# A change to a kernel

A Trainium2 kernel in Tile. Each change is traced through the code before it is run; then its result is given, and at the end why.

## The inputs

From the reference program:

~~~python
D_MODEL = 1024
BATCH = 1
SEQ = 256
DEPTH = 1
CHUNK = 64
MIX_WIDTH = D_MODEL
GLA_HEADS = 4
GLA_DV = (MIX_WIDTH // 2) // GLA_HEADS
GLA_DK = GLA_DV // 2
GLA_GATE_RANK = 16
GLA_GATE_NORM = 16.0
RET_HEADS = 4
RET_DV = (MIX_WIDTH // 2) // RET_HEADS
RET_DK = RET_DV // 2
ROPE_BASE = 10000.0
N_EXPERTS = 32
TOP_K = 4
D_FF = D_MODEL
SWIGLU_ALPHA = 1.702
SWIGLU_LIMIT = 7.0
MOE_BLOCK = 256
LN_EPS = 1e-5
MAX_STREAM_OFFSET = 4096
DEEPNORM_ALPHA = (2.0 * DEPTH) ** 0.25
DEEPNORM_BETA = (8.0 * DEPTH) ** -0.25
PROJ_SIZES = (GLA_HEADS * GLA_DK, GLA_HEADS * GLA_DK, GLA_HEADS * GLA_DV, GLA_HEADS * GLA_DV, GLA_GATE_RANK,
              RET_HEADS * RET_DK, RET_HEADS * RET_DK, RET_HEADS * RET_DV, RET_HEADS * RET_DV)
PROJ_WIDTH = sum(PROJ_SIZES)
VALUE_BLOCKS = (2, 7)
kernel_name = 'hybrid_gla_retention_moe_deepnorm'
_first_inputs = setup_inputs
_narrow_inputs = setup_inputs
~~~

The reference program's inputs, by name, type and shape:

~~~text
x: float32 [1, 256, 1024]
positions: int32 [1, 256]
ln_in_g: float32 [1024]
ln_in_b: float32 [1024]
w_in: float32 [1, 1024, 3088]
gla_gate_w: float32 [1, 16, 256]
gla_gate_b: float32 [1, 256]
gla_norm_g: float32 [1, 128]
ret_norm_g: float32 [1, 512]
ret_norm_b: float32 [1, 512]
w_out: float32 [1, 1024, 1024]
ln1_g: float32 [1, 1024]
ln1_b: float32 [1, 1024]
router_w: float32 [1, 1024, 32]
router_b: float32 [1, 32]
moe_w1: float32 [1, 32, 1024, 2048]
moe_b1: float32 [1, 32, 2048]
moe_w2: float32 [1, 32, 1024, 1024]
moe_b2: float32 [1, 32, 1024]
ln2_g: float32 [1, 1024]
ln2_b: float32 [1, 1024]
~~~

## The kernel

This version passes the check below. Parts that the changes do not touch are left out, as marked.

~~~python
import math
from contextlib import ExitStack
import numpy as np
import concourse.bass as bass
import concourse.tile as tile
from concourse import mybir
from concourse.bass import ds
from concourse.masks import make_identity
from concourse._compat import with_exitstack
F32 = mybir.dt.float32
F32R = mybir.dt.float32r
I32 = mybir.dt.int32
U8 = mybir.dt.uint8
AF = mybir.ActivationFunctionType
ALU = mybir.AluOpType
AX = mybir.AxisListType
P = 128
D = 1024
S = 256
KC = D // P
NT = S // P
CH = 64
NCH = S // CH
E = 32
CAP = 64
EPS = 1e-5
ALPHA = 2.0 ** 0.25
BIG = 3.0e38
SIGM = "sigmoid_and_others"
WARM = (12, 24, 5)
WARM2 = 10
NS = 20
WH, WL = 3, 2
TRIG = "trig_and_small"
EXPLN = "natural_log_exp_and_others"
GIN, BIN, G1, B1, G2, B2, RG, RB, GG, IVF, SGN, NROW = 0, 8, 16, 24, 32, 40, 48, 52, 56, 57, 58, 59
@with_exitstack
def tile_layer(ctx: ExitStack, tc: tile.TileContext, x, positions, rows_d, bc_d, gate_d, w_in, wglr_d,
               w_out, rw_d, router_b, bias_d, moe_w1, moe_w2, out):
    nc = tc.nc
    V, A, G, T = nc.vector, nc.scalar, nc.gpsimd, nc.tensor
    def pool(stack, name, bufs=1, **kw):
        return stack.enter_context(tc.tile_pool(name=name, bufs=bufs, **kw))
    const = pool(ctx, "const")
    slots_pool = pool(ctx, "slots")
    psum = pool(ctx, "psum", bufs=2, space=bass.MemoryType.PSUM)
    late = ctx.enter_context(ExitStack())
    hl = pool(late, "hl", side="right")
    def bank(tag, name):
        return psum.tile([P, 512], F32, tag=tag, name=name, bufs=4 if tag == "h" else 2)
    def slot(i, name, dt=F32):
        if i == NS + 1:
            return pair_room(name, dt)
        if i == NS:
            return const.tile([P, 2048], dt, tag="tokA", name=name)
        return slots_pool.tile([P, 2048], dt, tag=f"s{i}", name=name)
    def pair_room(name, dt=F32):
        return mp.tile([P, 2056], dt, tag="ay", name=name)[:, 0:2048]
    def cut(tl, sizes, kinds):
        res_, at = [], 0
        for n, kd in zip(sizes, kinds):
            v = tl[:, at:at + n]
            at += n
            res_.append(v if kd is None else v.rearrange(kd[0], **kd[1]))
        assert at <= 2048
        return res_
    CT = ("p (c t) -> p c t", dict(c=2))
    def granule(i, src, k, n, name):
        g = slot(i, name).rearrange("p (k n) -> p k n", k=k)
        nc.sync.dma_start(g, src.rearrange("(k p) n -> p k n", p=P))
        return g
    def preload(table, after):
        with tc.issue_after(after.ins):
            A.preload_act_table_set(table)
    xt = const.tile([P, NT, D], F32, name="xt", tag="tokA")
# ... lines 76 to 89 left out
    def w_cols(c0, name, sl):
        return [granule(sl[kh], wi[kh * 512:(kh + 1) * 512, c0:c0 + 512], 4, 512, f"{name}{kh}") for kh in range(2)]
# ... lines 92 to 98 left out
    ident = const.tile([P, P], F32, name="ident")
# ... lines 100 to 108 left out
    up = const.tile([P, P], U8, name="up")
    G.tensor_copy(up, upf)
    ones = const.tile([P, P], F32, name="ones")
# ... lines 112 to 116 left out
    seats = const.tile([P, CAP], F32, name="seats")
    G.iota(seats, pattern=[[1, CAP]], base=1, channel_multiplier=0, allow_small_or_imprecise_dtypes=True)
    sel = const.tile([P, E], F32, name="sel")
# ... lines 120 to 123 left out
    lx = const.tile([P, NT, E + 4], F32, name="lx")
    G.memset(lx[:, :, E:], BIG)
    warm = bank("y", "warm")
    def keep_warm(n, after=None, src=None):
        with tc.issue_after(after.ins) if after else ExitStack():
            for _ in range(n):
                last = T.transpose(warm[:, 0:P], ident if src is None else src, ident)
        return last
    keep_warm(WARM[1], keep_warm(WARM[0]), xt[:, 0, 0:P])
    def small(name, n, tag, dt=F32):
        return const.tile([P, n], dt, name=name, tag=f"{tag}{n}", bufs=2)
    def newton(y, w, ve, vh=None):
        if vh is not None:
            V.scalar_tensor_tensor(w, y, vh, y, op0=ALU.mult, op1=ALU.mult)
        else:
            V.tensor_mul(w, y, y)
            V.scalar_tensor_tensor(w, w, -0.5, ve, op0=ALU.mult, op1=ALU.mult)
        return V.scalar_tensor_tensor(y, w, 1.5, y, op0=ALU.add, op1=ALU.mult)
    rstd_exp = []
    def rstd_act(var, name, after=None):
        vh, y, w = (small(name + q, 1, q) for q in ("_v", "_y", "_w"))
        V.tensor_scalar(vh, var, -0.5, -0.5 * EPS, op0=ALU.mult, op1=ALU.add)
        A.activation(y, vh, AF.Ln, scale=-2.0)
        rstd_exp.append(A.activation(y, y, AF.Exp, scale=-0.5))
        with tc.issue_after(after().ins) if after else ExitStack():
            newton(y, w, None, vh)
        return y
    def rstd_dve(var, n, name):
        ve, y, w = (small(name + q, n, q) for q in ("_v", "_y", "_w"))
        V.tensor_scalar(ve, var, EPS, None, op0=ALU.add)
        V.tensor_scalar(y.bitcast(I32), ve.bitcast(I32), -0.5, 1597463007.0, op0=ALU.mult, op1=ALU.add)
        for _ in range(3):
            newton(y, w, ve)
        return y
    def stats_tiles(name):
        return (const.tile([P, 2, 6], F32, name=name + "_st", tag="lnst", bufs=2),
                const.tile([P, 2], F32, name=name + "_mv", tag="lnmv", bufs=2))
    highs, lows = [], []
    def split(src, k, n, name, into=None, eng=V):
        if into is None:
            into = (hl.tile([P, 512], F32R, name=name + "_h", tag="wh", bufs=WH),
                    hl.tile([P, 512], F32R, name=name + "_l", tag="wl", bufs=WL))
        hi, lo = (v[:, 0:k * n].rearrange("p (k n) -> p k n", k=k) for v in into)
        with tc.issue_after(first_h.ins) if len(highs) == 2 else ExitStack():
            highs.append(A.activation(hi, src, AF.Copy))
        lows.append(eng.tensor_sub(lo, src, hi.bitcast(F32)))
        return hi, lo
    hTh, hTl = (slot(i, nm, F32R).rearrange("p (q t k s) -> p q t k s", q=2, t=NT, k=4) for i, nm in ((11, "hTh"), (12, "hTl")))
    res = const.tile([P, NT, D], F32, name="res")
    mvs, rs, lasts = [], [], {}
    def centred(t, q):
        qs = slice(q * 512, (q + 1) * 512)
        with tc.issue_after(lasts["n"].ins) if q else ExitStack():
            return V.scalar_tensor_tensor(res[:, t, qs], xt[:, t, qs], mvs[t][:, 0:1], gb0[:, 0, qs], op0=ALU.subtract, op1=ALU.mult)
# ... lines 178 to 203 left out
    cols = const.tile([P, NROW], F32, name="cols")
    def columns():
        pc = bank("m", "pc")
        with tc.issue_after(lasts["p"].ins):
            T.transpose(pc[:, :NROW], rows[:NROW], ident[:NROW, :NROW])
        A.activation(cols, pc[:, :NROW], AF.Copy)
    def chunk(v, k, t=None):
        return v[:, k // 4, :, k % 4, :] if t is None else v[:, k // 4, t, k % 4, :]
    def proj_T(w, name, early=False):
        ps = [bank("h", f"p_{name}{j}").rearrange("p (c t) -> p c t", c=2) for j in range(2)]
        for kh in range(2):
# ... lines 215 to 233 left out
    logs = hl.tile([P, 2048], F32, name="logs", tag="oTh")
# ... lines 235 to 239 left out
        A.activation(raw, pr, AF.Copy, scale=0.125 if j else 1.0)
# ... lines 241 to 244 left out
    A.activation(gqT, pq, AF.Copy, scale=0.125)
# ... lines 246 to 249 left out
    MAGIC = 12582912.0
# ... lines 251 to 259 left out
        A.activation(sin, ang, AF.Sin, scale=cols[:, SGN:SGN + 1])
# ... lines 261 to 266 left out
    ghl = hl.tile([P, 512], F32R, name="glr_hl", tag="wh", bufs=WH)[:, 0:KC * 48].rearrange("p (k n) -> p k n", k=KC)
# ... lines 268 to 286 left out
    ends, eb, enb, edb = cut(hl.tile([P, 2048], F32, name="decays", tag="oTl"), (2 * NCH, 512, 512, 512),
                             (("p (n s) -> p n s", dict(s=1)), CT, CT, CT))
    V.tensor_scalar(lm, pz, 0.0, None, op0=ALU.min)
    with tc.issue_after(last_sin.ins):
        A.activation(la, pz, AF.Abs)
        A.activation(la, la, AF.Exp, scale=-1.0)
        A.activation(la, la, AF.Ln, bias=1.0)
# ... lines 294 to 309 left out
    def rotate(raw, rot):
        V.tensor_mul(rot, raw, cos[:, None, :].to_broadcast([P, 2, S]))
# ... lines 312 to 321 left out
    def decays():
        V.tensor_copy(ends, b4[:, :, CH - 1:CH])
        V.tensor_sub(edb.rearrange("p c (n s) -> p (c n) s", s=CH), ends.to_broadcast([P, 2 * NCH, CH]), b4)
        A.activation(enb, pb, AF.Exp, scale=-1.0)
        A.activation(eb, pb, AF.Exp)
        last_exp[0] = A.activation(edb, edb, AF.Exp)
    def own_keys():
        V.tensor_mul(kn, gkT, enb)
        A.activation(ka4[:, 1::2, :], kn4[:, 1::2, :], AF.Copy)
    def own_queries():
        V.tensor_mul(qe, gqT, eb)
        A.activation(qx[:, :, 0:CH], qe[:, :, P:P + CH], AF.Copy)
    def end_keys():
        V.tensor_mul(kd, gkT, edb)
        A.activation(ka4[:, 0::2, :], kd4[:, 0::2, :], AF.Copy)
        A.activation(kx[:, :, CH:P], kd[:, :, CH:P], AF.Copy)
    def cross():
        for c in range(2):
            V.tensor_scalar(kx[:, c, 0:CH], kd[:, c, 0:CH], eb[:, c, 2 * CH - 1:2 * CH], None, op0=ALU.mult)
            V.tensor_scalar(qx[:, c, CH:P], qe[:, c, P + CH:S], eb[:, c, 3 * CH - 1:3 * CH], None, op0=ALU.mult)
# ... lines 342 to 352 left out
    his = [bank("m", f"hi{par}").rearrange("p (n c i) -> p n c i", n=2, c=2) for par in range(2)]
    with tc.issue_after(rv_mm.ins):
        for n in range(2):
            s0 = n * P
            for c in range(2):
                for par, r in enumerate(half):
                    T.matmul(los[par][0:CH, n, c, 0:CH], kn[r, c, s0:s0 + CH], qe[r, c, s0:s0 + CH],
                             start=True, stop=True)
                for par, r in enumerate(half):
                    T.matmul(los[par][:, n, c, CH:P], ka[r, c, s0:s0 + P], qe[r, c, s0 + CH:s0 + P],
                             start=True, stop=True)
                for par, r in enumerate(half):
                    T.matmul(his[par][:, n, c, :], ke[r, c, s0:s0 + P], qn[r, c, s0:s0 + P], start=True, stop=True)
    for par in range(2):
        mine = sg[:, 0:2, par:4:2, :]
        lo, hi = los[par], his[par]
        A.activation(mine[0:CH, :, :, 0:CH], lo[0:CH, :, :, 0:CH], AF.Copy)
        A.activation(mine[:, :, :, CH:P], lo[:, :, :, CH:P], AF.Copy)
        for n in range(2):
            for c in range(2):
                V.copy_predicated(mine[:, n, c], up, hi[:, n, c])
    crs = [bank("y", f"cr{par}").rearrange("p (c i) -> p c i", c=4) for par in range(2)]
    for c in range(2):
        for par, r in enumerate(half):
            T.matmul(crs[par][:, c, :], kx[r, c, :], qx[r, c, :], start=True, stop=True)
    for par in range(2):
        A.activation(sg[:, 2, par:4:2, :], crs[par][:, 0:2, :], AF.Copy)
    def mixed(sc, v, name):
        banks = []
        for t in range(NT):
            po = bank("y", f"po_{name}{t}").rearrange("p (h e) -> p h e", h=4)
            for h in range(4):
                e = slice(h * P, (h + 1) * P)
                if t == 0:
                    T.matmul(po[:, h, :], sc[:, 0, h, :], v[:, 0, e], start=True, stop=True)
                else:
                    T.matmul(po[:, h, :], sc[:, 2, h, :], v[:, 0, e], start=True, stop=False)
                    T.matmul(po[:, h, :], sc[:, 1, h, :], v[:, 1, e], start=False, stop=True)
            banks.append(po)
        return banks
    o = const.tile([P, NT, 8, P], F32, name="o", tag="tokA")
    ms = rows[:, 32:40].rearrange("p (t h) -> p t h", t=NT)
    gst = rows[:, 40:88].rearrange("p (t h s) -> p t h s", t=NT, h=4)
    gmv = rows[:, 88:104].rearrange("p (t h s) -> p t h s", t=NT, h=4)
    po = mixed(sg, gv, "gla")
    for t in range(NT):
        for h in range(4):
            A.activation(upf, po[t][:, h, :], AF.Square, accum_out=ms[:, t, h:h + 1])
    ms = ms.rearrange("p t h -> p (t h)")
    V.tensor_scalar(ms, ms, 1.0 / P, None, op0=ALU.mult)
    r = rstd_dve(ms, 8, "rms")
    for t in range(NT):
        for h in range(4):
            if h % 2:
                A.activation(o[:, t, h, :], po[t][:, h, :], AF.Identity, scale=r[:, 4 * t + h:4 * t + h + 1])
            else:
                V.tensor_scalar(o[:, t, h, :], po[t][:, h, :], r[:, 4 * t + h:4 * t + h + 1], None, op0=ALU.mult)
    prs = [bank("y" if h < 2 else "m", f"ps_ret{h}").rearrange("p (b i) -> p b i", b=4) for h in range(4)]
    for c in range(2):
        for par, r in enumerate(half):
            T.matmul(prs[2 * c + par][:, 0:2, :], rotk[r, c, 0:P], rotq[r, c, :], start=True, stop=True)
        for par, r in enumerate(half):
            T.matmul(prs[2 * c + par][:, 2, :], rotk[r, c, P:S], rotq[r, c, P:S], start=True, stop=True)
    for h in range(4):
        V.tensor_mul(sr[:, 0:3:2, h, :], prs[h][:, 0:2, :], dec[:, h, :].rearrange("p (b i) -> p b i", b=2))
        V.tensor_mul(sr[:, 1, h, :], prs[h][:, 2, :], dec[:, h, 0:P])
    po = mixed(sr, rv, "ret")
    for t in range(NT):
        for h in range(4):
            V.bn_stats(gst[:, t, h, :], po[t][:, h, :])
            V.bn_aggr(gmv[:, t, h, :], gst[:, t, h, :])
    r = rstd_dve(gmv[:, :, :, 1].rearrange("p t h -> p (t h)"), 8, "gn")
    for t in range(NT):
        for h in range(4):
            V.tensor_scalar(o[:, t, 4 + h, :], po[t][:, h, :], gmv[:, t, h, 0:1], r[:, 4 * t + h:4 * t + h + 1],
                            op0=ALU.subtract, op1=ALU.mult)
    sl0, sl1, pr0, pr1, rwg, rwb = cut(
        slot(15, "misc2"), (512, 512, 256, 256, 256, 256),
        (None, None, None, None, ("p (k e) -> p k e", dict(k=KC)), ("p (k e) -> p k e", dict(k=KC))))
    nc.sync.dma_start(rwg, rw_d.rearrange("p (k e) -> p k e", k=KC))
    rbt = const.tile([P, E], F32, name="rbt")
    nc.sync.dma_start(rbt, router_b.to_broadcast([P, E]))
    G.tensor_mul(rwb, rwg, cols[:, B1:B1 + KC, None].to_broadcast([P, KC, E]))
    G.tensor_mul(rwg, rwg, cols[:, G1:G1 + KC, None].to_broadcast([P, KC, E]))
    rws = const.tile([P, 2, E], F32, name="rws")
    V.tensor_reduce(rws[:, 0, :], rwg.rearrange("p k e -> p e k"), axis=AX.X, op=ALU.add)
    V.tensor_reduce(rws[:, 1, :], rwb.rearrange("p k e -> p e k"), axis=AX.X, op=ALU.add)
    ncs = const.tile([P, E], F32, name="ncs")
    c0 = const.tile([P, E], F32, name="c0")
# ... lines 442 to 449 left out
    oTh = hl.tile([P, 2048], F32R, name="oTh").rearrange("p (c t) -> p c t", c=8)
    oTl = hl.tile([P, 2048], F32R, name="oTl").rearrange("p (c t) -> p c t", c=8)
    last_sig = None
    for grp, w_g in enumerate((w_gg, w_rg)):
        for hh, pgt in enumerate(proj_T(w_g, f"gate{grp}")):
            pt = bank("m", f"poT{grp}{hh}").rearrange("p (h t) -> p h t", h=2)
            sl = (sl1 if hh else sl0).rearrange("p (c t) -> p c t", c=2)
            last_sig = A.activation(sl, pgt, AF.Sigmoid)
            V.tensor_mul(sl, sl, pgt)
            for h in range(2):
                c = hh * 2 + h
                for t in range(NT):
                    T.transpose(pt[:, h, t * P:(t + 1) * P], o[:, t, grp * 4 + c, :], ident)
                pr_ = pr1 if h else pr0
                if grp == 0:
                    V.scalar_tensor_tensor(pr_, pt[:, h, :], cols[:, GG:GG + 1], sl[:, h, :], op0=ALU.mult, op1=ALU.mult)
                else:
                    A.activation(pr_, pt[:, h, :], AF.Identity, bias=cols[:, RB + c:RB + c + 1], scale=cols[:, RG + c:RG + c + 1])
                    V.tensor_mul(pr_, pr_, sl[:, h, :])
                A.activation(oTh[:, grp * 4 + c, :], pr_, AF.Copy)
                G.tensor_sub(oTl[:, grp * 4 + c, :], pr_, oTh[:, grp * 4 + c, :].bitcast(F32))
    preload(EXPLN, last_sig)
    pm = [[bank("h", f"pm{t}{n}") for n in range(2)] for t in range(NT)]
    def mix_unit(kk, n, parts, t):
        ts = slice(t * P, (t + 1) * P)
        for i, (a, b) in enumerate(((oTh, 0), (oTl, 0), (oTh, 1))):
            mm = T.matmul(pm[t][n], a[:, kk, ts], parts[b][:, 0, :], start=(kk == 0 and i == 0), stop=(kk == 7 and i == 2))
        return mm
    held = {}
    for kk in range(8):
        if kk >= 6:
            sp = cut(slot(3 if kk == 6 else 2, f"w_out{kk}", F32R), (512,) * 4, (None,) * 4)
        for n in range(2):
            parts = split(wo[kk // 2][:, kk % 2:kk % 2 + 1, n * 512:(n + 1) * 512], 1, 512, f"wo{kk}{n}",
                          into=sp[2 * n:2 * n + 2] if kk >= 6 else None)
            if kk < 6:
                for t in range(NT):
                    mix_unit(kk, n, parts, t)
            else:
                held[kk, n] = parts
    mask = const.tile([P, NT, E], F32, name="mask")
    gate = const.tile([P, NT, E], F32, name="gate")
    pos = const.tile([P, NT, E], F32, name="pos")
    top = const.tile([P, NT, 8], F32, name="top")
# ... lines 494 to 496 left out
    chain = [None]
    def in_order(fn):
        with tc.issue_after(chain[0].ins) if chain[0] else ExitStack():
            mm = fn()
        chain[0] = mm or chain[0]
    def stream(t, n, m):
        banks = [bank("h" if t and n else "m", f"ps1T{t}{n}{at}") for at in range(0, 512, m)]
        s1T = sl1 if n else sl0
        tr, rt_ = [], []
        for at in range(0, 512, m):
            cs_ = slice(n * 512 + at, n * 512 + at + m)
            V.scalar_tensor_tensor(res[:, t, cs_], res[:, t, cs_], ALPHA, pm[t][n][:, at:at + m], op0=ALU.mult, op1=ALU.add)
            def turn(at=at, pt=banks[at // m]):
                for k in range(at, at + m, P):
                    last = T.transpose(pt[:, k:k + P], res[:, t, n * 512 + k:n * 512 + k + P], ident)
                done.append(A.activation(s1T[:, at:at + m], pt[:, at:at + m], AF.Copy))
                return last
            def logits(at=at):
                for k in range(at // P, (at + m) // P):
                    last = T.matmul(pls[:, t, :], s1T[:, k * P:(k + 1) * P], rwg[:, 4 * n + k, :],
                                    start=(t == 0 and n == 0 and k == 0), stop=(n == 1 and k == 3), skip_group_check=True)
                return last
            tr.append(turn)
            rt_.append(logits)
        V.bn_stats(ln1[t][0][:, n, :], res[:, t, n * 512:(n + 1) * 512])
        return tr, rt_
    done = []
# ... lines 524 to 537 left out
    def rank(t):
        for j in range(t + 1):
            mm = T.matmul(pk[:, t, :], upto if j == t else ones, mask[:, j, :], start=False, stop=(j == t), skip_group_check=True)
        V.tensor_mul(pos[:, t, :], pk[:, t, :], mask[:, t, :])
        return mm
    def unit(kk, n, t):
        in_order(lambda: mix_unit(kk, n, held[kk, n], t))
    for n in range(2):
        unit(6, n, 0)
        unit(7, n, 0)
    tr0, rt0 = stream(0, 0, 512)
    in_order(tr0[0])
    unit(6, 0, 1)
    tr1, rt1 = stream(0, 1, 512)
    in_order(tr1[0])
    in_order(rt0[0])
    unit(7, 0, 1)
    in_order(rt1[0])
    norm = [route(0)]
    unit(6, 1, 1)
    tr0, rt0 = stream(1, 0, 512)
    in_order(tr0[0])
    unit(7, 1, 1)
    tr1, rt1 = stream(1, 1, 256)
    for fn in (rt0[0], tr1[0], tr1[1], lambda: rank(0), rt1[0], rt1[1]):
        in_order(fn)
    norm.append(route(1))
    for t, (nmr, r) in enumerate(norm):
        with tc.issue_after(done[2 if t == 0 else 4].ins):
            A.activation(res[:, t, :], res[:, t, :], AF.Identity, bias=nmr, scale=r)
    late.close()
    mp = pool(ctx, "mp", side="right", reuse_waits="tile")
    bt = mp.tile([P, 3, 512], F32R, name="bt")
    def load_biases():
        for a in range(3):
            bs = mp.tile([P, 512], F32, name=f"bs{a}", tag="glu", bufs=2)
            for j in range(2):
                q = 2 * a + j
                src = bias_d[32 * (q % 4):32 * (q % 4) + 32, q // 4 * 512:q // 4 * 512 + 512]
                for r0 in (64 * j, 64 * j + 32):
                    with tc.issue_after(chain[0].ins):
                        nc.sync.dma_start(bs[r0:r0 + 32], src)
            with tc.issue_after(lasts["xa"].ins):
                A.activation(bt[:, a, :], bs, AF.Copy)
            for r0 in (32, 96):
                V.tensor_sub(bt[r0:r0 + 32, a, :], bs[r0:r0 + 32], bt[r0:r0 + 32, a, :].bitcast(F32))
    def finish_routing():
        pn = bank("m", "pn")
        for j in range(NT):
            in_order(lambda: T.matmul(pn[:, 0:E], ones, mask[:, j, :], start=(j == 0), stop=(j == NT - 1)))
        most = const.tile([1, 1], F32, name="most")
        mosti = const.tile([1, 1], I32, name="mosti")
        V.tensor_reduce(most, pn[0:1, 0:E], axis=AX.X, op=ALU.max)
        V.tensor_copy(mosti, most)
        for t in range(NT):
            ex = small(f"ex{t}", E, "lt")
            gsum = small(f"gsum{t}", 1, "gsum")
            with tc.issue_after(lasts["xv"].ins):
                V.tensor_scalar(ex, lx[:, t, 0:E], top[:, t, 4:5], None, op0=ALU.subtract)
            A.activation(ex, ex, AF.Exp)
            V.scalar_tensor_tensor(gate[:, t, :], ex, 1.0, mask[:, t, :], op0=ALU.mult, op1=ALU.mult, accum_out=gsum)
            V.reciprocal(gsum, gsum)
            V.tensor_scalar(gate[:, t, :], gate[:, t, :], gsum, None, op0=ALU.mult)
        return mosti
    def gather(pos2, name, between=None):
        hot = mp.tile([P, NT, P], F32, name="hot" + name, tag="hot")
        xg = mp.tile([P, KC, P], F32, name="xg" + name, tag="xg")
        px = [bank("m", f"px{name}{kk}").rearrange("p (k s) -> p k s", k=4) for kk in range(2)]
        def tile_products(t):
            for c in range(KC):
                in_order(lambda: T.matmul(px[c // 4][:, c % 4, :], res[:, t, c * P:(c + 1) * P], hot[:, t, :],
                                          start=(t == 0 and c % 4 == 0), stop=(t == NT - 1 and c % 4 == 3), skip_group_check=True))
        for t in range(NT):
            if between and t:
                in_order(between)
            V.tensor_tensor(hot[:, t, :].rearrange("p (e s) -> p e s", e=2),
                            seats[:, None, :].to_broadcast([P, 2, CAP]),
                            pos2[:, t, :, None].to_broadcast([P, 2, CAP]), op=ALU.is_equal)
            tile_products(t)
        for c in range(KC):
            gs, bs = cols[:, G1 + c:G1 + c + 1], cols[:, B1 + c:B1 + c + 1]
            if c >= 4:
                lasts["xa"] = A.activation(xg[:, c, :], px[c // 4][:, c % 4, :], AF.Identity, bias=bs, scale=gs)
            else:
                lasts["xv"] = V.tensor_scalar(xg[:, c, :], px[c // 4][:, c % 4, :], gs, bs, op0=ALU.mult, op1=ALU.add)
        return hot, xg
    def pair_product(ps, lhs, k, ws, last=False, first=False):
        for i in range(2):
            in_order(lambda: T.matmul(ps[i * CAP:(i + 1) * CAP, :], lhs[:, k, i * CAP:(i + 1) * CAP], ws[i],
                                      start=first, stop=last, skip_group_check=True))
    def set_bias(ps, bsel, nb, at=0, last=False):
        r0 = 64 * (nb % 2)
        in_order(lambda: T.matmul(ps, bsel[r0:r0 + 64, :], bt[r0:r0 + 64, nb // 2, at:at + ps.shape[-1]], start=not last, stop=last,
                                  skip_group_check=True, tile_position=(r0, 0)))
    def selector(sel2, name):
        bsel = mp.tile([P, P], F32R, name="bsel" + name, tag="bsel")
        G.tensor_copy(bsel.rearrange("p (e s) -> p e s", e=2), sel2[:, :, None].to_broadcast([P, 2, CAP]))
        return bsel
    def hidden(xg, sel2, load, name, within=None, bias_last=False, head=0):
        bsel = selector(sel2, name)
        blocks = (0, 2, 1, 3)
        ps = [bank("h", f"ph{name}{b}") for b in blocks]
        ws = {}
        def product(k, j):
            b = blocks[j]
            if k == 0 and not bias_last:
                set_bias(ps[j], bsel, b)
            if k not in ws:
                ws[k] = [load("w1", i, k) for i in range(2)]
            pair_product(ps[j], xg, k, [w[:, b * 512:(b + 1) * 512] for w in ws[k]], k == KC - 1 and not bias_last, k == 0 and bias_last)
        for jj in (range(2), range(2, 4)):
            for k in range(head):
                for j in jj:
                    product(k, j)
        for k in range(KC):
            if k >= head:
                for j in range(4):
                    product(k, j)
            if within and k in within:
                within[k]()
        if bias_last:
            for j, b in enumerate(blocks):
                set_bias(ps[j], bsel, b, last=True)
        turns_, sigs = zip(*(activate(hf, ps[2 * hf:2 * hf + 2], name) for hf in range(2)))
        return turns_, bsel, sigs[-1]
    def turned(turns_, name, tag="y", home=None):
        if home is None:
            home = pair_room("ay" + name)
        aT, y = home[:, 0:D].rearrange("p (k s) -> p k s", k=KC), home[:, D:2 * D]
        for turn in turns_:
            turn(aT, tag)
        return aT, y
    last_act = [None]
    def activate(hf, ps, name):
        pglu, plin = ps
        glu = mp.tile([P, 512], F32, name=f"glu{name}{hf}", tag="glu", bufs=2)
        with tc.issue_after(last_act[0].ins) if hf else ExitStack():
            V.tensor_scalar(glu, pglu, 7.0, None, op0=ALU.min)
        sig = A.activation(pglu, glu, AF.Sigmoid, scale=1.702)
        V.tensor_scalar(plin, plin, 7.0, -7.0, op0=ALU.min, op1=ALU.max)
        V.tensor_mul(glu, glu, pglu)
        last_act[0] = V.scalar_tensor_tensor(glu, plin, 1.0, glu, op0=ALU.add, op1=ALU.mult)
        units = glu.rearrange("s (g p k) -> s g k p", g=2, k=2)
        def turn(aT, tag):
            pa = bank(tag, f"pa{name}{hf}").rearrange("p (k s) -> p k s", k=4)
            for k in range(4):
                in_order(lambda: T.transpose(pa[:, k, :], units[:, k // 2, k % 2, :], ident))
            A.activation(aT[:, hf * 4:hf * 4 + 4, :], pa, AF.Copy)
        return turn, sig
    def biased(bsel, name, tag="y"):
        py = [bank(tag, f"py{name}{n}") for n in range(2)]
        for n in range(2):
            set_bias(py[n], bsel, 4 + n)
        return py
    def outputs(aT, y, py, load, name, between=None):
        for g in range(4):
            ws = [load("w2", i, g) for i in range(2)]
            for k in range(2):
                for n in range(2):
                    pair_product(py[n], aT, 2 * g + k, [w.rearrange("p (k n) -> p k n", k=2)[:, k, n * 512:(n + 1) * 512] for w in ws],
                                 g == 3 and k == 1)
            if g == 0 and between:
                between()
        for n in range(2):
            A.activation(y[:, n * 512:(n + 1) * 512], py[n], AF.Copy)
        return y
    def gated(hot, gate2, name):
        hog = mp.tile([P, NT, P], F32, name="hog" + name, tag="hog")
        for t in range(NT):
            h_ = hot[:, t, :].rearrange("p (e s) -> p e s", e=2)
            G.tensor_tensor(hog[:, t, :].rearrange("p (e s) -> p e s", e=2), h_,
                            gate2[:, t, :, None].to_broadcast([P, 2, CAP]), op=ALU.mult)
        pg_ = bank("m", "pg" + name).rearrange("p (t s) -> p t s", t=4)
        for t in range(NT):
            in_order(lambda: T.transpose(pg_[:, t, :], hog[:, t, :], ident))
        gT = mp.tile([P, NT, P], F32, name="gT" + name, tag="gT", bufs=2)
        A.activation(gT, pg_[:, 0:NT, :], AF.Copy)
        return gT
    def row_slot(i, c_, name):
        rs = slot(i, name).rearrange("p (a n) -> p a n", a=2)
        nc.sync.dma_start(rs[0:1], rows_d[c_:c_ + 16, :].rearrange("(o a k) p -> o a (k p)", o=1, a=2))
        return rs
    def spread(row, tag, name):
        ps = bank(tag, name)
        in_order(lambda: T.matmul(ps, ones[0:1, :], row, start=True, stop=True))
        return ps
    st2 = const.tile([P, NT, 2, 6], F32, name="st2")
    mv2 = const.tile([P, NT, 2], F32, name="mv2")
    nmr2 = const.tile([P, 1], F32, name="nmr2")
    def scatter(y, gT, at, n, name, stats=False, tag="m", first=False):
        for t in range(NT):
            po = bank(tag, f"po{name}{at}{t}")
            in_order(lambda: T.matmul(po[:, 0:n], gT[:, t, :], y[:, at:at + n], start=True, stop=True))
            if first:
                V.tensor_copy(acc[:, t, at:at + n], po[:, 0:n])
            else:
                V.tensor_add(acc[:, t, at:at + n], acc[:, t, at:at + n], po[:, 0:n])
            if stats:
                V.bn_stats(st2[:, t, at // 512, :], acc[:, t, at:at + n])
    order = [5, 14, 17, 6, 7, 13, 16, 18, 19, 8, 9, NS, 0, 1, 11, NS + 1, 12, 10, 4, 3, 2, 15]
    ring = [s_ for s_ in order if s_ < NS]
    seq = [0]
    kept = None
    def next_slot():
        while True:
            i = seq[0]
            seq[0] += 1
            s_ = order[i] if i < len(order) else ring[(i - len(order)) % NS]
            if s_ != kept:
                return s_
    NP = E // 2
    hots, xgs = {}, {}
    def begin(p, between=None):
        hots[p], xgs[p] = gather(pos[:, :, 2 * p:2 * p + 2], f"_{p}", between)
    begin(0, lambda: rank(1))
    acc = None
    gb2 = None
    gTs, ys = {}, {}
    routed = []
    def gates(p):
        if p == 0:
            routed.append(finish_routing())
        gTs[p] = gated(hots[p], gate[:, :, 2 * p:2 * p + 2], f"_{p}")
    def finish(p):
        for n in range(2):
            scatter(ys[p], gTs[p], n * 512, 512, f"_{p}", tag="my"[n], first=(p == 0))
    def residual(rs):
        for n in range(2):
            ns = slice(n * 512, (n + 1) * 512)
            pg1, pb1 = (spread(rs[0:1, a, ns], "m", f"h1{n}{a}") for a in range(2))
            for t in range(NT):
                h1 = mp.tile([P, 512], F32, name=f"h1_{n}{t}", tag="glu", bufs=2)
                V.scalar_tensor_tensor(h1, res[:, t, ns], ALPHA, pg1, op0=ALU.mult, op1=ALU.mult)
                V.tensor_add(acc[:, t, ns], acc[:, t, ns], h1)
                V.scalar_tensor_tensor(acc[:, t, ns], pb1, ALPHA, acc[:, t, ns], op0=ALU.mult, op1=ALU.add)
    def gains(rs):
        for n in range(2):
            ns = slice(n * 512, (n + 1) * 512)
            for a in range(2):
                A.activation(rs[:, a, ns], spread(rs[0:1, a, ns], "m", f"gb2{a}{n}"), AF.Copy)
    def middle(p):
        if p == 0:
            gates(0)
            load_biases()
            return
        finish(p - 1)
        if p == 5:
            residual(row_slot(next_slot(), G1, "gb1"))
        if p == NP - 2:
            gains(gb2)
    def loader(p, name):
        def load(what, i, g):
            w = slot(next_slot(), f"{what}{name}{i}_{g}")
            if what == "w1":
                nc.sync.dma_start(w, moe_w1[0, 2 * p + i][g * P:(g + 1) * P, :])
            else:
                nc.sync.dma_start(w.rearrange("p (k n) -> p k n", k=2),
                                  moe_w2[0, 2 * p + i][g * 2 * P:(g + 1) * 2 * P, :].rearrange("(p k) n -> p k n", k=2))
            return w
        return load
    waiting = None
    for p in range(NP):
        nm = f"_{p}"
        load = loader(p, nm)
        if p:
            gates(p)
        if p == 1:
            acc = const.tile([P, NT, D], F32, name="acc", tag="tokA")
        if p == NP - 2:
            kept = next_slot()
            gb2 = row_slot(kept, G2, "gb2")
        within = {1: lambda: middle(p)}
        if p == NP - 1:
            fused = []
            def hold():
                fused.extend(bank("m", f"fused{t}") for t in range(NT))
                for t in range(NT):
                    in_order(lambda: T.matmul(fused[t], ident, acc[:, t, 512:D], start=True, stop=False, skip_group_check=True))
            def turn_waiting():
                waiting[0:0] = turned(waiting.pop(0), waiting[-1], "m")
            within = {3: turn_waiting, 6: hold}
        turns_, bsel, last_sig = hidden(xgs[p], sel[:, 2 * p:2 * p + 2], load, nm, within=within, bias_last=(p == 0), head=3 if p == NP - 1 else 0)
        if p + 1 < NP:
            begin(p + 1)
        if p < NP - 2:
            ys[p] = outputs(*turned(turns_, nm), biased(bsel, nm), load, nm)
        elif p == NP - 2:
            waiting = [turns_, biased(bsel, nm), load, nm]
    preload(EXPLN, last_sig)
    L = NP - 1
    aT, y = None, None
    both = []
    def between():
        both.extend(turned(turns_, nm, "h", slot(next_slot(), "ay_last")))
    ys[L - 1] = outputs(*waiting, between=between)
    aT, y = both
    y_old = ys[L - 1]
    py = biased(bsel, "_last", "h")
    cs = [slice(n * 512, (n + 1) * 512) for n in range(2)]
    for g in range(2):
        ws = [load("w2", i, g).rearrange("p (k n) -> p k n", k=2) for i in range(2)]
        for k in range(2):
            for n in range(2):
                pair_product(py[n], aT, 2 * g + k, [w[:, k, cs[n]] for w in ws])
        if g == 0:
            scatter(y_old, gTs[L - 1], 0, 512, "_old", tag="y")
            for t in range(NT):
                in_order(lambda: T.matmul(fused[t], gTs[L - 1][:, t, :], y_old[:, 512:D], start=False, stop=False, skip_group_check=True))
    loads = []
    for n in range(2):
        ws = [slot(next_slot(), f"w2{nm}{i}_c{n}").rearrange("p (k n) -> p k n", k=4) for i in range(2)]
        for g in range(2):
            for k in ((slice(0, 1), slice(1, 2)) if n and g else (slice(0, 2),)):
                for i in range(2):
                    src = moe_w2[0, 2 * L + i][(2 + g) * 2 * P:(3 + g) * 2 * P, cs[n]].rearrange("(p k) n -> p k n", k=2)
                    with tc.issue_after(loads[-1].ins) if loads else ExitStack():
                        loads.append(nc.sync.dma_start(ws[i][:, 2 * g:2 * g + 2, :][:, k, :], src[:, k, :]))
        for k in range(4):
            if n and k == 2:
                scatter(y, gTs[L], 0, 512, "_last", stats=True, tag="y")
            pair_product(py[n], aT, 4 + k, [w[:, k, :] for w in ws], k == 3)
        A.activation(y[:, cs[n]], py[n], AF.Copy)
    for t in range(NT):
        in_order(lambda: T.matmul(fused[t], gTs[L][:, t, :], y[:, 512:D], start=False, stop=True, skip_group_check=True))
        V.bn_stats(st2[:, t, 1, :], fused[t])
    done_slot = next_slot()
    pz = [bank("h", f"pz{n}") for n in range(2)]
    for n in range(2):
        in_order(lambda: T.matmul(pz[n], ones[0:1, :], gb2[0:1, 1, cs[n]], start=True, stop=False, skip_group_check=True))
    warm2 = bank("y", "warm2")
    for _ in range(WARM2):
        in_order(lambda: T.transpose(warm2[:, 0:P], ident, ident))
    def norm_out(src, name):
        ob = slot(done_slot, "out" + name).rearrange("p (t n) -> p t n", t=NT)
        for t in (1, 0):
            V.bn_aggr(mv2[:, t, :], st2[:, t])
        ve, r = small("ln2_v" + name, 2, "_v"), small("ln2_y" + name, 2, "_y")
        last = V.tensor_scalar(ve, mv2[:, :, 1], EPS, None, op0=ALU.add)
        A.activation(r, ve, AF.Ln)
        A.activation(r, r, AF.Exp, scale=-0.5)
        u = slot(spare, "u" + name).rearrange("p (t n) -> p t n", t=NT)
        def after(fn):
            nonlocal last
            with tc.issue_after(last.ins):
                last = fn()
        def centre(t, n):
            after(lambda: V.scalar_tensor_tensor(u[:, t, cs[n]], src(t, n), mv2[:, t, 0:1], gb2[:, 0, cs[n]], op0=ALU.subtract, op1=ALU.mult))
        centre(1, 0)
        after(lambda: newton(r, small("ln2_w" + name, 2, "_w"), ve))
        dg = mp.tile([P, P], F32, name="dg" + name, tag="bsel")
        A.activation(dg, ident, AF.Copy, scale=r[:, 1:2])
        centre(1, 1)
        for n in range(2):
            in_order(lambda: T.matmul(pz[n], dg, u[:, 1, cs[n]], start=False, stop=True, skip_group_check=True))
            lasts["out"] = A.activation(ob[:, 1, cs[n]], pz[n], AF.Copy)
            nc.sync.dma_start(out[0, P:2 * P, cs[n]], ob[:, 1, cs[n]])
        for n in range(2):
            centre(0, n)
            after(lambda: V.scalar_tensor_tensor(ob[:, 0, cs[n]], u[:, 0, cs[n]], r[:, 0:1], gb2[:, 1, cs[n]], op0=ALU.mult, op1=ALU.add))
            nc.sync.dma_start(out[0, 0:P, cs[n]], ob[:, 0, cs[n]])
    spare = next_slot()
    norm_out(lambda t, n: fused[t] if n else acc[:, t, cs[0]], "")
    with tc.issue_after(lasts["out"].ins):
        for t in range(NT):
            A.activation(acc[:, t, 512:D], fused[t], AF.Copy)
    count = nc.values_load(routed[0][0:1, 0:1], min_val=0, max_val=S)
    w1r = moe_w1[0].rearrange("e d n -> (e d) n")
    w2r = moe_w2[0].rearrange("e d n -> (e d) n")
    free = [s_ for s_ in ring if s_ not in (kept, done_slot, spare)]
    chain[0] = None
    with tc.If(count > CAP):
        for r in range(1, S // CAP):
            V.tensor_scalar(pos, pos, -float(CAP), None, op0=ALU.add)
            with tc.For_i(0, NP, 1) as p:
                nm = f"_r{r}"
                chain[0] = None
                hot, xg = gather(pos[:, :, 0:2], nm)
                gT = gated(hot, gate[:, :, 0:2], nm)
                at_ = [0]
                def load(what, i, g):
                    w = slot(free[at_[0] % len(free)], f"{what}{nm}{i}_{g}")
                    at_[0] += 1
                    if what == "w1":
                        nc.sync.dma_start(w, w1r[ds(p * (2 * D) + (i * D + g * P), P), :])
                    else:
                        nc.sync.dma_start(w.rearrange("p (k n) -> p k n", k=2),
                                          w2r[ds(p * (2 * D) + (i * D + g * 2 * P), 2 * P), :].rearrange("(p k) n -> p k n", k=2))
                    return w
                turns_, bsel, _ = hidden(xg, sel[:, 0:2], load, nm)
                y = outputs(*turned(turns_, nm), biased(bsel, nm), load, nm)
                for n in range(2):
                    scatter(y, gT, n * 512, 512, nm)
                for tl in (pos, gate, sel):
                    tmp = mp.tile([P, NT, E], F32, name="turn", tag="hog")
                    tmp = tmp if tl is not sel else tmp[:, 0, :]
                    V.tensor_copy(tmp[..., 0:E - 2], tl[..., 2:E])
                    V.tensor_copy(tmp[..., E - 2:E], tl[..., 0:2])
                    V.tensor_copy(tl, tmp)
        chain[0] = None
        for t in range(NT):
            for c in range(2):
                V.bn_stats(st2[:, t, c, :], acc[:, t, cs[c]])
        pz = [bank("h", f"pzr{n}") for n in range(2)]
        for n in range(2):
            in_order(lambda: T.matmul(pz[n], ones[0:1, :], gb2[0:1, 1, cs[n]], start=True, stop=False, skip_group_check=True))
        preload(EXPLN, A.activation(nmr2, st2[:, 0, 0, 0:1], AF.Copy))
        norm_out(lambda t, n: acc[:, t, cs[n]], "_r")
_OUT = (1, S, D)
def _laid_out(i):
    f = np.float32
    inv_freq = f(1) / (f(10000) ** np.linspace(0, 1, 32, dtype=f))
    rows = np.concatenate([np.asarray(v).reshape(-1) for v in (
        i['ln_in_g'], i['ln_in_b'], i['ln1_g'], i['ln1_b'], i['ln2_g'], i['ln2_b'], i['ret_norm_g'], i['ret_norm_b'], i['gla_norm_g'],
        np.tile(inv_freq, 4), np.tile(np.repeat(f([-1, 1]), 32), 2))]).reshape(NROW, P)
    bc = np.stack([np.asarray(i[n]).reshape(-1) for n in ('ln_in_g', 'ln_in_b')])
    gate = np.concatenate([i['gla_gate_w'][0], i['gla_gate_b'], np.zeros((15, S), f)])
    wglr = np.asarray(i['w_in'])[0][:, 1536:1552].reshape(KC, P, 16).transpose(1, 0, 2).reshape(P, KC * 16)
    rw = np.asarray(i['router_w'])[0].reshape(KC, P, E).transpose(1, 0, 2).reshape(P, KC * E)
# ... lines 956 to 959 left out
    for q in range(2):
        bias[32 * q:32 * q + 32, 1] = b2[:, q * 512:(q + 1) * 512]
    return {'x': i['x'], 'positions': i['positions'], 'rows': rows, 'bc': bc, 'gate': gate, 'w_in': i['w_in'],
            'wglr': wglr, 'w_out': i['w_out'], 'rw': rw, 'router_b': i['router_b'],
            'bias': bias.reshape(P, 1024), 'moe_w1': i['moe_w1'], 'moe_w2': i['moe_w2']}
def kernel(**inputs):
    import concourse.bacc as _bacc
    from concourse.bass_utils import run_bass_kernel_spmd as _run
    nc = _bacc.Bacc("TRN2", target_bir_lowering=False, num_devices=1)
    arrays, args = {}, []
    for name, a in _laid_out(inputs).items():
        a = np.ascontiguousarray(a)
        arrays[f"in_{name}_dram"] = a
        args.append(nc.dram_tensor(f"in_{name}_dram", a.shape, mybir.dt.from_np(a.dtype), kind="ExternalInput").ap())
    args.append(nc.dram_tensor("out_0_dram", _OUT, F32, kind="ExternalOutput").ap())
    with tile.TileContext(nc, schedule_with_timeline_sim=True) as tc:
        tile_layer(tc, *args)
    r = _run(nc, [arrays], core_ids=[0])
    return r.results[0]["out_0_dram"]
~~~

## The check

Each version is built for the chip and then run in the instruction-level simulator with its race detector on. The run must end, and the outputs must be finite and agree with the reference within bounds. A version can fail by a data race, a semaphore race, a deadlock, NaN or inf, wrong values, a read of memory that it has not written, or a refusal by the build. The simulator fills memory that was never written with NaN and refuses most reads of bytes that still belong to an earlier tile. Tile gives a tile its slot at its first write; tiles of one tag take their slots in the order in which the code first writes them, while other ready work may be reordered; a deadlock over slots is found when the kernel is built.

## Change 1, to the kernel above

~~~diff
--- before.py
+++ after.py
@@ -699,8 +699,9 @@
             if g == 0 and between:
                 between()
         for n in range(2):
-            A.activation(y[:, n * 512:(n + 1) * 512], py[n], AF.Copy)
-        return y
+            if y is not None:
+                A.activation(y[:, n * 512:(n + 1) * 512], py[n], AF.Copy)
+        return y if y is not None else py
     def gated(hot, gate2, name):
         hog = mp.tile([P, NT, P], F32, name="hog" + name, tag="hog")
         for t in range(NT):
@@ -713,6 +714,21 @@
         gT = mp.tile([P, NT, P], F32, name="gT" + name, tag="gT", bufs=2)
         A.activation(gT, pg_[:, 0:NT, :], AF.Copy)
         return gT
+    def gated_slots(hot, gate2, name):
+        gT = mp.tile([P, NT, P], F32R, name="gT" + name, tag="gT", bufs=2)
+        pg_ = bank("m", "pg" + name).rearrange("p (t s) -> p t s", t=4)
+        for t in range(NT):
+            in_order(lambda: T.transpose(pg_[:, t, :], hot[:, t, :], ident))
+        for t in range(NT):
+            in_order(lambda: T.matmul(pg_[:, NT, 0:2], hot[:, t, :], gate2[:, t, :], start=(t == 0), stop=(t == NT - 1), skip_group_check=True))
+        A.activation(gT, pg_[:, 0:NT, :], AF.Copy)
+        gs = const.tile([P, 1], F32, name="gs" + name, tag="nmr1", bufs=2)
+        for i in range(2):
+            A.activation(gs[i * CAP:(i + 1) * CAP], pg_[i * CAP:(i + 1) * CAP, NT, i:i + 1], AF.Copy)
+        return gT, gs
+    def split_rows(py, gs, hi, lo):
+        A.activation(hi, py, AF.Copy, scale=gs)
+        V.scalar_tensor_tensor(lo, py, gs, hi.bitcast(F32), op0=ALU.mult, op1=ALU.subtract)
     def row_slot(i, c_, name):
         rs = slot(i, name).rearrange("p (a n) -> p a n", a=2)
         nc.sync.dma_start(rs[0:1], rows_d[c_:c_ + 16, :].rearrange("(o a k) p -> o a (k p)", o=1, a=2))
@@ -757,7 +773,7 @@
     def gates(p):
         if p == 0:
             routed.append(finish_routing())
-        gTs[p] = gated(hots[p], gate[:, :, 2 * p:2 * p + 2], f"_{p}")
+        gTs[p] = (gated if p < NP - 2 else gated_slots)(hots[p], gate[:, :, 2 * p:2 * p + 2], f"_{p}")
     def finish(p):
         for n in range(2):
             scatter(ys[p], gTs[p], n * 512, 512, f"_{p}", tag="my"[n], first=(p == 0))
@@ -829,9 +845,18 @@
     both = []
     def between():
         both.extend(turned(turns_, nm, "h", slot(next_slot(), "ay_last")))
-    ys[L - 1] = outputs(*waiting, between=between)
-    aT, y = both
-    y_old = ys[L - 1]
+    def halves(name):
+        w = slot(next_slot(), name, F32R).rearrange("p (a n) -> p a n", a=2)
+        return w[:, 0, :], w[:, 1, :]
+    def add_up(ps, parts, gT, t, n, start, stop):
+        for i, v in enumerate(parts):
+            in_order(lambda: T.matmul(ps, gT[:, t, :], v[:, n * 512:(n + 1) * 512], start=start and i == 0, stop=stop and i == 1, skip_group_check=True))
+    old, new = halves("y_old"), halves("y_last")
+    waiting[1] = None
+    py_old = outputs(*waiting, between=between)
+    for n in range(2):
+        split_rows(py_old[n], gTs[L - 1][1], *(v[:, n * 512:(n + 1) * 512] for v in old))
+    aT, _ = both
     py = biased(bsel, "_last", "h")
     cs = [slice(n * 512, (n + 1) * 512) for n in range(2)]
     for g in range(2):
@@ -840,9 +865,12 @@
             for n in range(2):
                 pair_product(py[n], aT, 2 * g + k, [w[:, k, cs[n]] for w in ws])
         if g == 0:
-            scatter(y_old, gTs[L - 1], 0, 512, "_old", tag="y")
             for t in range(NT):
-                in_order(lambda: T.matmul(fused[t], gTs[L - 1][:, t, :], y_old[:, 512:D], start=False, stop=False, skip_group_check=True))
+                po = bank("y", f"po_old{t}")
+                add_up(po, old, gTs[L - 1][0], t, 0, True, True)
+                V.tensor_add(acc[:, t, 0:512], acc[:, t, 0:512], po)
+            for t in range(NT):
+                add_up(fused[t], old, gTs[L - 1][0], t, 1, False, False)
     loads = []
     for n in range(2):
         ws = [slot(next_slot(), f"w2{nm}{i}_c{n}").rearrange("p (k n) -> p k n", k=4) for i in range(2)]
@@ -854,12 +882,18 @@
                         loads.append(nc.sync.dma_start(ws[i][:, 2 * g:2 * g + 2, :][:, k, :], src[:, k, :]))
         for k in range(4):
             if n and k == 2:
-                scatter(y, gTs[L], 0, 512, "_last", stats=True, tag="y")
+                for t in range(NT):
+                    po = bank("y", f"po_last{t}")
+                    add_up(po, new, gTs[L][0], t, 0, True, True)
+                    V.tensor_add(acc[:, t, 0:512], acc[:, t, 0:512], po)
+                    V.bn_stats(st2[:, t, 0, :], acc[:, t, 0:512])
             pair_product(py[n], aT, 4 + k, [w[:, k, :] for w in ws], k == 3)
-        A.activation(y[:, cs[n]], py[n], AF.Copy)
-    for t in range(NT):
-        in_order(lambda: T.matmul(fused[t], gTs[L][:, t, :], y[:, 512:D], start=False, stop=True, skip_group_check=True))
-        V.bn_stats(st2[:, t, 1, :], fused[t])
+        split_rows(py[n], gTs[L][1], *(v[:, cs[n]] for v in new))
+    for i in range(2):
+        for t in range(NT):
+            in_order(lambda: T.matmul(fused[t], gTs[L][0][:, t, :], new[i][:, 512:D], start=False, stop=(i == 1), skip_group_check=True))
+            if i:
+                V.bn_stats(st2[:, t, 1, :], fused[t])
     done_slot = next_slot()
     pz = [bank("h", f"pz{n}") for n in range(2)]
     for n in range(2):
@@ -890,22 +924,21 @@
         for n in range(2):
             in_order(lambda: T.matmul(pz[n], dg, u[:, 1, cs[n]], start=False, stop=True, skip_group_check=True))
             lasts["out"] = A.activation(ob[:, 1, cs[n]], pz[n], AF.Copy)
-            nc.sync.dma_start(out[0, P:2 * P, cs[n]], ob[:, 1, cs[n]])
+            nc.scalar.dma_start(out[0, P:2 * P, cs[n]], ob[:, 1, cs[n]])
         for n in range(2):
             centre(0, n)
             after(lambda: V.scalar_tensor_tensor(ob[:, 0, cs[n]], u[:, 0, cs[n]], r[:, 0:1], gb2[:, 1, cs[n]], op0=ALU.mult, op1=ALU.add))
-            nc.sync.dma_start(out[0, 0:P, cs[n]], ob[:, 0, cs[n]])
+            nc.scalar.dma_start(out[0, 0:P, cs[n]], ob[:, 0, cs[n]])
     spare = next_slot()
     norm_out(lambda t, n: fused[t] if n else acc[:, t, cs[0]], "")
-    with tc.issue_after(lasts["out"].ins):
-        for t in range(NT):
-            A.activation(acc[:, t, 512:D], fused[t], AF.Copy)
     count = nc.values_load(routed[0][0:1, 0:1], min_val=0, max_val=S)
     w1r = moe_w1[0].rearrange("e d n -> (e d) n")
     w2r = moe_w2[0].rearrange("e d n -> (e d) n")
     free = [s_ for s_ in ring if s_ not in (kept, done_slot, spare)]
     chain[0] = None
     with tc.If(count > CAP):
+        for t in range(NT):
+            A.activation(acc[:, t, 512:D], fused[t], AF.Copy)
         for r in range(1, S // CAP):
             V.tensor_scalar(pos, pos, -float(CAP), None, op0=ALU.add)
             with tc.For_i(0, NP, 1) as p:
~~~

### Trace

1. Hunks in the diff's order.
   - `outputs`: skips the copy into `y` when it is None and returns `py`.
   - New `gated_slots`: F32R `gT` (tag gT), bank m `pg`, and `gs` [P,1] in const tag "nmr1". New `split_rows`.
   - `gates`: chooses `gated_slots` for p = 14 and 15.
   - Tail: new `halves` and `add_up`; `old`, `new` take two ring slots; `waiting[1] = None`; `y_old` is gone.
   - The `_old` and `_last` scatters become `add_up` plus `tensor_add`. The fused sums take hi and lo parts.
   - `norm_out`: output DMAs move from SP to ACT.
   - The copy of `fused` into `acc` moves inside `tc.If`.

2. Does `waiting[1] = None` hit y? After p = 14, waiting is `[turns_, py, load, nm]`. `turn_waiting` pops the turns and inserts (aT, y), giving `[aT, y, py, load, nm]`. Index 1 is y. `outputs(aT, None, py, load, name, between=...)` runs all eight k steps and returns the two banks. Every other call passes a real y and still gets y back. Closed.

3. `gates` now stores tuples for 14 and 15. `finish(p - 1)` runs from `middle(p)`, and at p = 15 `within` is {3, 6} without `middle`, so the last call is finish(13), whose entry is a plain tile. Later uses are `gTs[L - 1][0]`, `[1]`, `gTs[L][0]`, `[1]`. No tuple reaches `scatter`. The overflow loop calls `gated` directly.

4. `gated_slots` arithmetic. `pg_` is [P, 4, 128] in a 2 KiB bank. The transposes fill blocks 0 and 1; the matmul writes `pg_[:, 2, 0:2]`, columns 256 and 257. lhsT is `hot[:, t, :]` (K 128 tokens, M 128 slots) and rhs `gate2[:, t, :]` is [128, 2], both F32. The start at t = 0 clears bits across the bank, but the Trainium skill's PSUM page says that only bits are cleared and data stays, so the transposed blocks remain readable. t = 1 accumulates because t = 0 set the bits of those two columns. No other group is open in this bank.

5. Meaning of `gs`. Slot rows 0..63 belong to expert 2p and rows 64..127 to 2p+1. `gs[0:64]` reads column 0 and `gs[64:128]` column 1, from matching partitions. A filled seat gets its token's gate and an empty seat gets 0. All 128 rows are written before `split_rows` reads them. `gT` becomes the transposed one-hot matrix, exact in F32R. Sum over slots of onehot × (gs × y) equals the earlier (onehot × gate) × y.

6. Is tag "nmr1" safe? Two `gs` tiles take bufs=2. The printed `norm` pairs are consumed by the `res` activations long before p = 14. The lines of `route` that would use that tag are left out. `small` forms tags such as "nmr" + "1" with bufs=2, and its one-column F32 shape is the same as here. Nothing printed takes this tag after gs 15, so both stay live to the end.

7. Tags gT and hot. gT13 is last read by finish(13) at k = 1 of p = 14; gT14 is the other buffer. gT15 is first written at the start of p = 15, after those reads in chain order. F32R has the same four bytes. `hot` has one buffer: its PE reads in `gated_slots` precede `hidden(p)`, and `begin(p + 1)` writes afterwards, with Tile waiting for those reads.

8. Could bank counts deadlock? At p = 15 `pg` (m) is drained before `turn_waiting` takes m banks at k = 3, and `fused` takes both m banks at k = 6. After that the outer code takes no m bank. The two y banks are `py_old`; after `split_rows` reads them, po_old0 and po_old1 take y, then po_last0 and po_last1, then warm2. Each predecessor is drained by an earlier V read. The h use is unchanged. No holder needs a later allocation.

9. `split_rows` legality. ACT computes `Copy` with an AP scale, a form also used for `dg`, from PSUM to an F32R SBUF row. V reads one PSUM tensor (py), scalar gs, and one SBUF tensor (hi viewed as F32), and writes F32R. The Trainium skill's PSUM page allows at most one PSUM tensor input on VectorE, and this has one. ACT and V read the same bank, but V needs hi, so the two reads are ordered. The result is hi + lo = gs × py to nearly fp32.

10. Ring slots. `kept` is skipped, so 19 distinct slots rotate. Counted from `halves`: old 1, new 2, w2_14 group 0 at 3 and 4, ay_last 5, the other groups 6 to 11, w2_15 at 12 to 15, c0 at 16 and 17, c1 at 18 and 19, done 20, spare 21. Do 20 and 21 land on live data? Item 20 reuses old's slot and item 21 reuses new's. old is last read by the g == 0 products. new is last read by the final fused products, whose results feed `bn_stats`, `bn_aggr` and only then `u`. Both reuses come after the last reads, so no cycle. ay_last (5) would need item 24 to be overtaken.

11. Do old and new wait on something stuck? Item j reuses w1_15's item j-3 from item 4 on; items 1 to 3 reuse late w1_14 slots. All are consumed by `hidden` products that precede `outputs` in the chain. `old` and `new` are filled by ACT and V, so the SP load queue never blocks on their writes.

12. `add_up` flags. po_old: hi start True, lo stop True, over 512 columns. fused: opened by ident × acc with start, old parts False/False, final hi then lo, with stop at i = 1. `fused[t]` is read by `bn_stats` only when i = 1. Both operands are F32R within each new product. For po_last at n = 1, k = 2, columns 0:512 of new were filled by `split_rows` at the end of n = 0. The final products read columns 512:1024, filled after n = 1. Stats index 0 is written at po_last and index 1 at the end.

13. ACT DMAs. `ob[:, 1, ...]` is written by ACT and then read by a DMA issued from ACT; issue order is not completion, and Tile adds the wait. For `ob[:, 0, ...]` ACT waits for V, and V's centre and scale steps need r, u inputs and gb2, none produced by a later ACT instruction. No cycle. The DMA page names ACT as an HWDGE issuer for plain copies. The DRAM rewrite in `_r` is a tracked access to the same tensor.

14. Moved `fused` copy. Inside `If` it is the first work, before any use of `acc` by the rounds. When count <= CAP nothing after needs acc's upper half. When count > CAP, `px` in the loop takes the m banks after the copies. This makes `fused` a tile written outside and last read inside the branch, with its banks reused in a nested loop. Program order there is copy, then loop, and the PE and V users outside came earlier. No printed line shows that release failing, but it is the least settled item.

15. Space: the two halves use existing ring tags, `gs` adds at most 64 bytes (two slots padded to 32), and `gT` is unchanged.

16. Weighing: operand legality, slots, banks and the algebra all close. The riskiest new access is the in-branch read of `fused` followed by reuse of its banks; the order of the copy lines before `For_i` closes it. Next is `u` landing in new's slot, closed by the path from `bn_stats` to `bn_aggr` to `centre`. A pass is the forecast.

Verdict before the run: it passes the check (chance of passing: 80 in 100).

### Result

The version deadlocked.

~~~text
DeadlockException: Deadlock detected!
Tile px_r10_5507 (needed by I-5493, BassTileLoopBlock from kernel.py::944) is waiting for a slot of tag 'm' of pool 'psum' (bufs=2); all of that tag's slots are held by fused0_5245, fused1_5246.
If the tiles on a line above must be live at the same time, raise bufs= for their tag or give some of them another tag.
  line 1008, in kernel: with tile.TileContext(nc, schedule_with_timeline_sim=True) as tc:
~~~

## Trying a fix

The message says that px_r10, the first gather bank of round r = 1, needed by the loop block at line 944, waits for tag 'm'. Its two banks are held by fused0 and fused1, from `hold`. The change moved `A.activation(acc[:, t, 512:D], fused[t], AF.Copy)` inside `with tc.If(count > CAP):`. That makes the branch, one unit for the scheduler, the last user of two outside tiles. Likely their releases can follow only the whole branch, while its nested loop needs both banks first: a circle that the copy's place before `For_i` does not break. A repair can end every use of `fused` before `tc.If`. Moving the loop's many 'm' users to 'y' would touch several helpers, so only the copy goes back; no other printed line in the branch reads an outside PSUM tile.

~~~diff
--- before.py
+++ after.py
@@ -932,4 +932,7 @@
     spare = next_slot()
     norm_out(lambda t, n: fused[t] if n else acc[:, t, cs[0]], "")
+    with tc.issue_after(lasts["out"].ins):
+        for t in range(NT):
+            A.activation(acc[:, t, 512:D], fused[t], AF.Copy)
     count = nc.values_load(routed[0][0:1, 0:1], min_val=0, max_val=S)
     w1r = moe_w1[0].rearrange("e d n -> (e d) n")
@@ -938,6 +941,4 @@
     chain[0] = None
     with tc.If(count > CAP):
-        for t in range(NT):
-            A.activation(acc[:, t, 512:D], fused[t], AF.Copy)
         for r in range(1, S // CAP):
             V.tensor_scalar(pos, pos, -float(CAP), None, op0=ALU.add)
~~~

With the copies before the branch, both `fused` tiles release outside it, so px_r10 and px_r11 find two free 'm' banks, as in the passing kernel. The patch adds no tile and no bank. On ACT the copies follow the last `pz` copy and depend on no later branch work. What remains is what the deadlock hid: the F32R hi and lo products, the gate column in `gs`, and the output DMAs issued from ACT. Their algebra and waits appear sound. Chance of passing: 88 in 100.

The patched version passed the check.

The pass confirms that the slot cycle is gone and that the hi and lo products, `gs` and the ACT output DMAs hold together under the check; the patched version was not run on a chip. The patch cures the fault for the check. It gives up skipping the two copies when `count <= CAP`. Giving the loop's `m` users tag `y` instead remains untried.

## Why change 1 failed

A tile's slot is released only after all its accessors, and Tile schedules an `If` as one discrete unit, so a slot taken outside cannot be counted on to come free partway through the branch. Before the change the copies stood ahead of `tc.If`: `fused` had no accessor inside it, and both `m` slots could be released before `gather` in the loop asked for them.

On a chip. The build stops while the instructions are being ordered, so no program exists and nothing reaches a chip.

The trace in hindsight. Step 14 went wrong. It named the right place, `fused` as "a tile written outside and last read inside the branch, with its banks reused in a nested loop", and step 16 then closed it with "the order of the copy lines before `For_i`". That assumed a slot taken outside could be released in the middle of the `If`. The textual order of reads does not give a release point there.

Step 8 stopped its count of `m` banks at the branch and ended "No holder needs a later allocation". Yet inside `tc.For_i` `gather` takes two `m` banks, and `gated` and `scatter` take more, against two slots that the `fused` tiles still held.

The printed code showed it: both slots taken at k = 6 of the last pair, the last reads moved into the `If`, and `px` the first `m` tiles in the loop. The patched version differs from the failing one only in where those reads stand and in the `tc.issue_after(lasts["out"].ins)` that orders them, as in the kernel that passed.

The ring count of steps 10 and 11, 19 rotating slots, holds on recount.

To carry over. When a change moves the last read of a tile allocated outside a `tc.If` into it, check whether anything inside, a nested `For_i` above all, needs a slot of the same tag, and do not count on the slot being freed partway through the branch.
